# A change to a kernel

A Trainium2 kernel in raw Bass. Each change is traced through the code before it is run; then its result is given, and at the end why.

## The inputs

From the reference program:

~~~python
D_MODEL = 1024
BATCH = 1
SEQ = 128
DEPTH = 4
DEC_BATCH = 1
DEC_SEQ = 256
PAST_LEN = 128
GRID_W = 64
N_MIXERS = 4
Q_BLOCK = 128
RMS_EPS = 1e-6
ROPE_THETA = 10000.0
NEG_INF = -1e30
D_FF = 2816
FFN_RES = 0.5
N_MOD = 9
HEAD_DIM = 64
A_HEADS = 16
A_KV_HEADS = 4
A_WINDOW = 128
B_HEADS = 16
B_KV_HEADS = 4
C_HEADS = 16
C_Q_RANK = 384
C_KV_RANK = 256
C_NOPE = 64
C_ROPE = 32
C_V = 64
C_QK = C_NOPE + C_ROPE
D_HEADS = 16
NA_ROWS = 8
NA_COLS = 16
NA_QCOLS = 16
NA_KCOLS = 2 * NA_COLS
N_A = (DEPTH + 3) // 4
N_B = (DEPTH + 2) // 4
N_C = (DEPTH + 1) // 4
N_D = DEPTH // 4
kernel_name = 'hybrid_diffusion_interleaved_step'
~~~

The reference program's inputs, by name, type and shape:

~~~text
x_prompt: float32 [1, 128, 1024]
x_sample: float32 [1, 256, 1024]
cache_a_k: float32 [1, 1, 128, 4, 64]
cache_a_v: float32 [1, 1, 128, 4, 64]
cache_b_k: float32 [1, 1, 128, 4, 64]
cache_b_v: float32 [1, 1, 128, 4, 64]
cache_c_kv: float32 [1, 1, 128, 256]
cache_c_krope: float32 [1, 1, 128, 32]
cache_d_k: float32 [1, 1, 128, 16, 64]
cache_d_v: float32 [1, 1, 128, 16, 64]
c: float32 [1, 1024]
c_ctx: float32 [1024]
mod_w: float32 [4, 1024, 9216]
mod_b: float32 [4, 9216]
norm_ff1: float32 [4, 1024]
norm_mix: float32 [4, 1024]
norm_ff2: float32 [4, 1024]
ff1_w_gu: float32 [4, 1024, 5632]
ff1_w_down: float32 [4, 2816, 1024]
ff2_w_gu: float32 [4, 1024, 5632]
ff2_w_down: float32 [4, 2816, 1024]
a_w_qkv: float32 [1, 1024, 1536]
a_q_norm: float32 [1, 64]
a_k_norm: float32 [1, 64]
a_sink: float32 [1, 16]
a_w_o: float32 [1, 1024, 1024]
b_w_qkv: float32 [1, 1024, 1536]
b_q_norm: float32 [1, 64]
b_k_norm: float32 [1, 64]
b_w_o: float32 [1, 1024, 1024]
c_w_down: float32 [1, 1024, 672]
c_q_lnorm: float32 [1, 384]
c_kv_lnorm: float32 [1, 256]
c_w_uq: float32 [1, 384, 1536]
c_w_ukv: float32 [1, 256, 2048]
c_q_norm: float32 [1, 96]
c_k_norm: float32 [1, 96]
c_w_o: float32 [1, 1024, 1024]
d_w_qkv: float32 [1, 1024, 3072]
d_q_norm: float32 [1, 64]
d_k_norm: float32 [1, 64]
d_rpb: float32 [1, 16, 15, 31]
d_w_o: float32 [1, 1024, 1024]
~~~

## The kernel

This version passes the check below. Parts that the changes do not touch are left out, as marked.

~~~python
from contextlib import ExitStack
import numpy as np
import concourse.bass as bass
from concourse import mybir
ALU = mybir.AluOpType
ACT = mybir.ActivationFunctionType
AX = mybir.AxisListType
F32 = mybir.dt.float32
F32R = mybir.dt.float32r
P = 128
D = 1024
KD = D // P
N_CTX = 128
N_LAT = 256
N_TOK = N_CTX + N_LAT
TT = N_TOK // P
N_PAST = 128
# ... lines 18 to 21 left out
HD = 64
# ... lines 23 to 27 left out
C_Q_RANK, C_KV_RANK, C_ROPE, C_NOPE = 384, 256, 32, 64
KQ, KC = C_Q_RANK // P, C_KV_RANK // P
C_QK = C_NOPE + C_ROPE
# ... lines 31 to 35 left out
RMS_EPS = 1e-6
# ... lines 37 to 40 left out
GU_CHUNK = KD * 2 * P
DN_STEPS = KD
DN_CHUNK = KF * P
WO_STEPS = KD // 2
# ... lines 45 to 51 stand in the diff
C_UQ_W, C_UKV_W = 2 * C_QK, 2 * 2 * HD
C_UP_CHUNK = KQ * C_UQ_W + KC * C_UKV_W
SLOT = QKV_CHUNK
N_PART = 9
SLABS = ((0, 1), (2, 3, 4), (5, 6, 7), ())
SLAB_SLOTS = 4
# ... lines 58 to 64 stand in the diff
HPG = {"A": 4, "B": 4, "C": 2, "D": 2}
KVPG = {"A": 1, "B": 1, "C": 2, "D": 2}
def stage_kind(s):
    return "ABCD"[(s // 3) % 4] if s % 3 == 1 else "F"
def chunk_base():
    per = {"F": GU_STEPS + DN_STEPS, "A": 4 + WO_STEPS, "B": 4 + WO_STEPS,
           "C": 2 + 8 + WO_STEPS, "D": 8 + WO_STEPS}
    base = [0]
    for s in range(N_STAGE):
        assert base[-1] % 2 == 0
        base.append(base[-1] + per[stage_kind(s)])
    return base
CB = chunk_base()
def first_part(s):
# ... lines 79 to 84 stand in the diff
    def __init__(self, sem, start=0):
        self.sem, self.n, self.at = sem, start, {}
    def mark(self, key, times=1):
        self.at[key] = self.n
        self.n += times
    def after(self, key, i=0):
        return self.at[key] + i + 1
class Chain:
    def __init__(self, eng, s):
        self.eng, self.sem, self.base, self.per, self.i, self.local = eng, s, 0, 0, None, 0
# ... lines 95 to 97 left out
    def link(self, ins):
        ins.then_inc(self.sem, 1)
# ... lines 100 to 106 left out
def qkt_types(kind):
    if kind in "AB":
        return [("q", 0, P), ("q", 1, P), ("k", 0, P)]
    if kind == "D":
        return [("q", 0, P), ("k", 0, P)]
    return [("q", 0, C_QK), ("q", 1, C_QK), ("k", 0, C_QK), ("k", 1, C_QK)]
def build(nc, a, out):
    with ExitStack() as ctx:
        def sb(name, shape, dt=F32):
            return ctx.enter_context(nc.sbuf_tensor(name, shape, dt))[:]
        def sem(name):
            return ctx.enter_context(nc.semaphore(name))
        ps = ctx.enter_context(nc.psum_tensor("ps", [P, 8, 512], F32))[:]
        x = sb("x", [P, KD, N_TOK])
        h_hi = sb("h_hi", [P, KD, N_TOK], F32R)
        h_lo = sb("h_lo", [P, KD, N_TOK], F32R)
        w_raw = [sb(f"w_raw{i}", [P, SLOT]) for i in range(2)]
        w_hi, scaled = [], []
        for i in range(2):
            with ExitStack() as tail:
                tail.enter_context(nc.sbuf_tensor(f"w_hi{i}_chunk", [P, GU_CHUNK], F32R))
                scaled.append(tail.enter_context(nc.sbuf_tensor(f"scaled{i}", [P, D], F32))[:])
            w_hi.append(sb(f"w_hi{i}", [P, SLOT], F32R))
        w_lo = [sb(f"w_lo{i}", [P, SLOT], F32R) for i in range(2)]
# ... lines 131 to 151 left out
        w_split_hi = Count(sem("w_split_hi"))
        w_split_lo = Count(sem("w_split_lo"), 2)
        w_used = Count(sem("w_used"), 2)
        slab_scaled = sem("slab_scaled")
        slab_added = sem("slab_added")
        slab_summed = sem("slab_summed")
        part_turned = sem("part_turned")
        part_read = sem("part_read")
        act_ready = Count(sem("act_ready"), 2)
        x_updated = Count(sem("x_updated"), 2)
        sq_ready = Count(sem("sq_ready"))
        ssq_ready = Count(sem("ssq_ready"), 1)
        silu_ready = Count(sem("silu_ready"))
        act_hi_ready = Count(sem("act_hi_ready"))
        prod_ready = Count(sem("prod_ready"), 2)
        stats_made = Count(sem("stats_made"))
        ms_ready = Count(sem("ms_ready"))
        rstd_ready = Count(sem("rstd_ready"))
        diag_ready = Count(sem("diag_ready"))
        rbc_made = Count(sem("rbc_made"))
# ... lines 172 to 177 stand in the diff
        hrs_ready = Count(sem("hrs_ready"))
        qn_ready = Count(sem("qn_ready"))
        qkt_made = Count(sem("qkt_made"))
        qkt_ready = Count(sem("qkt_ready"))
        s_made = Count(sem("s_made"))
        max_ready = Count(sem("max_ready"))
        exp_ready = Count(sem("exp_ready"))
        pt_made = Count(sem("pt_made"))
        pt_ready = Count(sem("pt_ready"))
        o_made = Count(sem("o_made"))
        o_ready = Count(sem("o_ready"))
        ot_made = Count(sem("ot_made"))
        ot_hi_ready = Count(sem("ot_hi_ready"))
        ot_ready = Count(sem("ot_ready"))
        wo_half = Count(sem("wo_half"))
        c_raw_ready = sem("c_raw_ready")
        c_rstd_ready = Count(sem("c_rstd_ready"))
        kr_ready = Count(sem("kr_ready"))
        c_norm_ready = Count(sem("c_norm_ready"))
# ... lines 197 to 203 left out
        first_unit, kv_sent, n_kv = {}, {}, 0
        sq_ready.mark(-1, KD)
        ssq_ready.mark(-1, KD)
        for s in range(N_STAGE):
# ... lines 208 to 211 left out
            w_used.mark(s, n_chunks)
            if kind == "F":
                for c in (act_ready, silu_ready, act_hi_ready, prod_ready):
                    c.mark(s, GU_STEPS)
            else:
                first_unit[s] = s_made.n
                if kind == "C":
                    for key in ("ms", "kr", "cq"):
                        c_norm_ready.mark(key)
                    c_rstd_ready.mark("ms")
# ... lines 222 to 228 stand in the diff
                    qn_ready.mark((s, g))
                    types = len(qkt_types(kind))
                    qkt_made.mark((s, g), types)
                    qkt_ready.mark((s, g), types)
                    for u in range(len(units(kind))):
                        for c in (s_made, max_ready, exp_ready, pt_made, pt_ready, o_made, o_ready):
                            c.mark((s, g, u))
                    ot_made.mark((s, g))
                    ot_hi_ready.mark((s, g))
                    ot_ready.mark((s, g))
# ... lines 239 to 250 left out
        for kind in "FABCD":
# ... lines 252 to 329 left out
        for kind in "ABCD":
# ... lines 331 to 334 left out
        n_down = {"A": 0, "B": 0, "C": 2, "D": 0}
# ... lines 336 to 352 left out
        def added_to(part, k):
            return (KD - 1) * (part - 1) + k
# ... lines 355 to 477 left out
                            ins = pool.tensor_copy(v["cat"][:, :, h, C_NOPE:C_QK], v["kr"][:])
# ... lines 479 to 491 left out
        def _(pe):
# ... lines 493 to 503 left out
            def norm(s):
# ... lines 505 to 508 left out
                mm.then_inc(stats_made.sem, 1)
# ... lines 510 to 512 left out
            def gu_first(s):
                pe.wait_ge(w_split_lo.sem, w_split_lo.after(s, 0))
                w = [q[0][:, 0:GU_CHUNK].rearrange("p (k u c) -> p k u c", k=KD, u=2) for q in (w_hi, w_lo)]
                for k in range(KD):
                    pe.wait_ge(h_ready.sem, h_ready.after(s, k))
                    for u in range(2):
                        for i, (lh, rh) in enumerate(((w[0], h_hi), (w[0], h_lo), (w[1], h_hi))):
                            mm = pe.matmul(ps[:, u, 0:N_TOK], lh[:, k, u, :], rh[:, k, :],
                                           start=(k == 0 and i == 0), stop=(k == KD - 1 and i == 2))
                mm.then_inc(w_used.sem, 1)
            def gu_step(s, j, par):
                pe.wait_ge(w_split_hi.sem, w_split_hi.after(s, j))
# ... lines 525 to 531 left out
                pe.wait_ge(w_split_lo.sem, w_split_lo.after(s, j))
                for u in range(2):
                    for k in range(KD):
                        mm = pe.matmul(ps[:, 2 * par + u, 0:N_TOK], w[1][:, k, u, :], h_hi[:, k, :],
                                       start=False, stop=(k == KD - 1))
                mm.then_inc(w_used.sem, 1)
            def dn_step(s, m, par, first=False):
                c = GU_STEPS + m
                pe.wait_ge(w_split_hi.sem, w_split_hi.after(s, c))
# ... lines 541 to 544 left out
                for k in range(KF):
                    if first and k >= KF - 2:
                        pe.wait_ge(act_ready.sem, act_ready.after(s, k))
                    for y in (act_hi, act_lo):
                        pe.matmul(ps[:, par, 0:N_TOK], w_hi[par][:, k * P:(k + 1) * P],
                                  y[:, k * N_TOK:(k + 1) * N_TOK], start=(k == 0 and y is act_hi), stop=False)
                pe.wait_ge(w_split_lo.sem, w_split_lo.after(s, c))
                for k in range(KF):
                    mm = pe.matmul(ps[:, par, 0:N_TOK], w_lo[par][:, k * P:(k + 1) * P],
                                   act_hi[:, k * N_TOK:(k + 1) * N_TOK], start=False, stop=(k == KF - 1))
                mm.then_inc(w_used.sem, 1)
            def split_product(bank, cols, left, right, n, rows=P):
                for k in range(n):
                    for i, (lh, rh) in enumerate(((0, 0), (0, 1), (1, 0))):
# ... lines 559 to 611 stand in the diff
                        col = n + (2 if what == "k" else 0)
                        for t in range(4 if what == "k" else TT):
                            mm = pe.transpose(ps[0:w, bank, t * P:(t + 1) * P], v["cat"][:, t, col, :], ident[:])
                    else:
                        at = n * P if what == "q" else HPG[kind] * HD
                        for t in range(TT):
                            mm = pe.transpose(ps[:, bank, t * P:(t + 1) * P], v["qn"][:, t, at:at + P], ident[:])
                    mm.then_inc(qkt_made.sem, 1)
            def scores(s, g, u, uu):
# ... lines 621 to 633 stand in the diff
                for h in heads:
                    if kind == "C":
                        q = v["qt"][0:C_QK, h, t * P:(t + 1) * P]
# ... lines 637 to 641 left out
                    if what == "ctx":
                        mm = pe.matmul(ps[:, bank, h * P:(h + 1) * P], q, k[:, 0:P], start=True, stop=True)
                        if kind != "C" and h == HPG[kind] - 2:
                            chain.link(mm)
                    elif kind == "C":
                        mm = pe.matmul(ps[:, bank, 0:N_LAT + N_PAST], q, k[:, P:P + N_LAT + N_PAST],
                                       start=True, stop=True)
                    else:
                        cache = v["ck"][half, g, :]
                        pe.matmul(ps[:, bank, 0:N_LAT], q, k[:, P:P + N_LAT], start=True, stop=True)
                        mm = pe.matmul(ps[:, bank, N_LAT:N_LAT + N_PAST], q, cache, start=True, stop=True)
                mm.then_inc(s_made.sem, 1)
            def turn_p(s, g, u, uu):
# ... lines 655 to 661 stand in the diff
                                      tiles[kind]["p"][uu % 3][:, n * P:(n + 1) * P], ident[:])
                mm.then_inc(pt_made.sem, 1)
            def values(s, g, u, uu):
                kind = stage_kind(s)
                v = tiles[kind]
                what, h, t = units(kind)[u]
                pt, bank = v["pt"][uu % 2], B_O[uu % 2]
                pe.wait_ge(pt_ready.sem, pt_ready.after((s, g, u)))
                if u >= 2:
                    pe.wait_ge(o_ready.sem, o_ready.at[(s, g, u)] - 1)
                elif g >= 1:
                    pe.wait_ge(ot_ready.sem, ot_ready.after((s, g - 1)))
                def val(t, h):
# ... lines 675 to 681 left out
                    return v["raw"][g % 2][:, t, at:at + HD]
                if what == "ctx":
                    for h in range(HPG[kind]):
                        mm = pe.matmul(ps[:, bank, h * HD:(h + 1) * HD], pt[:, h * P:(h + 1) * P], val(0, h),
                                       start=True, stop=True)
                else:
                    for n in range(3):
                        mm = pe.matmul(ps[:, bank, 0:HD], pt[:, n * P:(n + 1) * P], val(n + 1, h),
                                       start=(n == 0), stop=(n == 2))
                mm.then_inc(o_made.sem, 1)
# ... lines 692 to 699 stand in the diff
                                          tiles[kind]["o"][:, t, n * P:(n + 1) * P], ident[:])
                mm.then_inc(ot_made.sem, 1)
            def compress(s):
                v = tiles["C"]
                for c in range(2):
                    w = C_DOWN_COLS[c]
                    pe.wait_ge(w_split_hi.sem, w_split_hi.after(s, c))
                    pe.wait_ge(w_split_lo.sem, w_split_lo.after(s, c))
                    if c == 0:
                        for k in range(KD):
                            pe.wait_ge(h_ready.sem, h_ready.after(s, k))
                            for t in range(TT):
                                for i, (lh, rh) in enumerate(((h_hi, w_hi), (h_hi, w_lo), (h_lo, w_hi))):
                                    mm = pe.matmul(ps[:, C_BANKS[0][t], 0:w], lh[:, k, t * P:(t + 1) * P],
                                                   rh[0][:, k * w:(k + 1) * w],
                                                   start=(k == 0 and i == 0), stop=(k == KD - 1 and i == 2))
                        mm.then_inc(w_used.sem, 1)
                        continue
                    for t in range(TT):
                        mm = split_product(
# ... lines 720 to 722 left out
                    mm.then_inc(w_used.sem, 1)
                pe.wait_ge(c_norm_ready.sem, c_norm_ready.after("cq"))
                for n in range(KQ + KC):
                    for t in range(TT):
                        mm = pe.transpose(ps[:, CT_BANKS[n], t * P:(t + 1) * P],
                                          v["cdn"][:, t, n * P:(n + 1) * P], ident[:])
                    mm.then_inc(c_t_made, 1)
                pe.wait_ge(c_t_ready, KQ + KC + 1)
# ... lines 731 to 735 left out
            for s in range(N_STAGE):
# ... lines 737 to 757 left out
                            dn_step(s, i + par, par)
                    continue
                n_g, n_u = GROUPS[kind], len(units(kind))
# ... lines 761 to 782 stand in the diff
                    n = n_down[kind] + n_g + c
                    par = n % 2
                    pe.wait_ge(w_split_hi.sem, w_split_hi.after(s, n))
                    pe.wait_ge(w_split_lo.sem, w_split_lo.after(s, n))
                    for b in range(2):
                        pe.wait_ge(x_updated.sem, x_updated.at[s] + 2 * c + b - 1)
                        at = lambda k: slice(k * 2 * P + b * P, k * 2 * P + (b + 1) * P)
                        mm = split_product(b, (0, N_TOK),
                                           lambda i, k: (w_hi, w_lo)[i][par][:, at(k)],
                                           lambda i, k: (v["oT_hi"], v["oT_lo"])[i][:, k, :], KD)
                        mm.then_inc(wo_half.sem if b == 0 else w_used.sem, 1)
        @block.scalar
        def _(act):
            chain = Chain(act, act_step)
            def split_hi(n, par, w):
                act.wait_ge(w_landed[par], landed(n))
                act.wait_ge(w_used.sem, n + par + 1)
                act.activation(w_hi[par][:, 0:w], w_raw[par][:, 0:w], ACT.Copy).then_inc(w_split_hi.sem, 1)
            def modulated_hi(s, k):
                act.wait_ge(xr_ready.sem, xr_ready.after(s, k))
                shift = mod[:, 3 * KD * (s % 3) + k, :]
                act.activation(h_hi[:, k, 0:P], tmp[k % 2][:, 0:P], ACT.Identity, bias=shift[:, 0:1])
# ... lines 805 to 811 stand in the diff
                act.activation(sums[:, 0, :] if k == 0 else scaled[k % 2][:], w, ACT.Copy,
                               scale=cond[:, k, 0:1]).then_inc(slab_scaled, 1)
            def square(s, m, par):
                act.wait_ge(x_updated.sem, x_updated.after(s, m))
                act.activation(sq[par][:], x[:, m, :] if isinstance(m, int) else
                               x[:, bass.ds(m, 1), :].rearrange("p o t -> p (o t)"),
                               ACT.Square).then_inc(sq_ready.sem, 1)
            def gu_step(s, j, par, w_next, part=None, slabs=()):
# ... lines 820 to 825 left out
                act.wait_ge(w_used.sem, w_used.after(s, j))
                act.activation(sil[par][:], ps[:, 2 * par, 0:N_TOK], ACT.Silu).then_inc(silu_ready.sem, 1)
                act.wait_ge(prod_ready.sem, prod_ready.after(s, j))
                act.activation(act_hi[:, bass.ds(j * N_TOK, N_TOK)], prod[par][:],
                               ACT.Copy).then_inc(act_hi_ready.sem, 1)
                scale_next(slabs[2:])
            def dn_step(s, m, par, w_next):
# ... lines 833 to 859 stand in the diff
                for i, (what, n, w) in enumerate(qkt_types(kind)):
                    act.wait_ge(qkt_made.sem, qkt_made.after((s, g), i))
                    dst = v["kt" if what == "k" else "qt"][0:w, n if what == "q" or kind == "C" else 0, :]
                    act.activation(dst, ps[0:w, QKT_BANKS[i], 0:dst.shape[1]], ACT.Copy).then_inc(qkt_ready.sem, 1)
            def probabilities(s, g, u, uu):
                kind = stage_kind(s)
                v = tiles[kind]
                what, h, t = units(kind)[u]
                st, p = v["stat"], v["p"][uu % 3]
                act.wait_ge(max_ready.sem, max_ready.after((s, g, u)))
                if uu >= 3 and uu - 3 >= first_unit[s]:
                    act.wait_ge(pt_made.sem, pt_made.at[(s, g, u)] - 2)
# ... lines 872 to 878 stand in the diff
                    ins = act.activation(st[:, uu % 3, 3, 0:n], st[:, uu % 3, 3, 0:n], ACT.Exp)
                ins.then_inc(exp_ready.sem, 1)
            def p_copy(s, g, u, uu):
                kind = stage_kind(s)
                what, _, _ = units(kind)[u]
                w = P * (HPG[kind] if what == "ctx" else 3)
                act.wait_ge(pt_made.sem, pt_made.after((s, g, u)))
                if uu - 2 >= first_unit[s]:
                    act.wait_ge(o_made.sem, o_made.at[(s, g, u)] - 1)
                act.activation(tiles[kind]["pt"][uu % 2][:, 0:w], ps[:, B_PT[uu % 2], 0:w],
                               ACT.Copy).then_inc(pt_ready.sem, 1)
            def o_hi(s, g):
                kind = stage_kind(s)
                v = tiles[kind]
                act.wait_ge(ot_made.sem, ot_made.after((s, g)))
                for n in range(HPG[kind] // 2):
                    ins = act.activation(v["oT_hi"][:, g * HPG[kind] // 2 + n, :], ps[:, B_O[n], 0:N_TOK], ACT.Copy)
                ins.then_inc(ot_hi_ready.sem, 1)
            def compress(s):
                v = tiles["C"]
                for c in range(2):
                    split_hi(CB[s] + 2 * c, 1 - c, width(s, c + 1))
                    act.wait_ge(w_used.sem, w_used.after(s, c))
# ... lines 902 to 909 left out
                for n in range(KQ + KC):
                    act.wait_ge(c_t_made, n + 1)
                    dst = v["cqT_hi"][:, n, :] if n < KQ else v["ckT_hi"][:, n - KQ, 0:N_TOK]
                    act.activation(dst, ps[:, CT_BANKS[n], 0:N_TOK], ACT.Copy).then_inc(c_hi_ready, 1)
                act.wait_ge(mixer_in, n_loads["C"])
                act.activation(v["ckT_hi"][:, :, N_TOK:N_TOK + N_PAST], v["cache"][:], ACT.Copy).then_inc(c_hi_ready, 1)
            def squares():
                for m in range(KD):
                    if m >= 2:
                        act.wait_ge(ssq_ready.sem, ssq_ready.after(-1, m - 2))
                    act.activation(sq[m % 2][:], x[:, m, :], ACT.Square).then_inc(sq_ready.sem, 1)
# ... lines 921 to 934 left out
            for s in range(N_STAGE):
# ... lines 936 to 938 left out
                if kind == "F":
# ... lines 940 to 953 left out
                    act.wait_ge(slab_added, added_to(first_part(s) + n_parts(s) - 1, KD - 1))
# ... lines 955 to 962 left out
                n_g, n_u, nd = GROUPS[kind], len(units(kind)), n_down[kind]
                def split_chunk(c):
                    if width(s, c):
                        split_hi(CB[s] + c - c % 2, c % 2, width(s, c))
# ... lines 967 to 987 stand in the diff
                        square(s, 2 * c + b, b)
        @block.vector
        def _(dve):
            chain = Chain(dve, dve_step)
            for c in (w_split_lo, prod_ready, act_ready, x_updated):
                dve.sem_inc(c.sem, 2)
            dve.sem_inc(ssq_ready.sem, 1)
            def split_lo(n, par, w):
                dve.wait_ge(w_split_hi.sem, n + par + 1)
                dve.tensor_tensor(w_lo[par][:, 0:w], w_raw[par][:, 0:w], w_hi[par][:, 0:w],
                                  ALU.subtract).then_inc(w_split_lo.sem, 1)
            def modulation(part, n):
# ... lines 1000 to 1002 left out
                for i in range(n):
# ... lines 1004 to 1008 left out
                                                            op0=ALU.add, op1=ALU.mult))
                    if (part + i) % 3 == 2 and stage_kind(q) == "F":
                        chain.link(dve.tensor_scalar(z, z, FFN_RES, None, ALU.mult))
# ... lines 1012 to 1018 stand in the diff
                        ins = dve.tensor_scalar(sums[:, c, :], w, cond[:, k, c:c + 1], None, ALU.mult)
                    else:
                        ins = dve.scalar_tensor_tensor(out=sums[:, c, :], in0=w, scalar=cond[:, k, c:c + 1],
                                                       in1=sums[:, c, :], op0=ALU.mult, op1=ALU.add)
                ins.then_inc(slab_summed, 1)
            def sum_partitions(part, at):
                dve.wait_ge(part_turned, part + 1)
# ... lines 1026 to 1028 left out
            def norm(s):
# ... lines 1030 to 1038 left out
                def low(k):
                    dve.wait_ge(h_hi_ready.sem, h_hi_ready.after(s, k))
                    for c, (i, j) in enumerate(((0, P), (P, N_TOK))):
                        ins = dve.scalar_tensor_tensor(out=h_lo[:, k, i:j], in0=tmp[k % 2][:, i:j],
                                                       scalar=m[:, k, c:c + 1], in1=h_hi[:, k, i:j],
                                                       op0=ALU.add, op1=ALU.subtract)
                    ins.then_inc(h_ready.sem, 1)
                for k in range(KD):
# ... lines 1047 to 1049 left out
                    for c, (i, j) in enumerate(((0, P), (P, N_TOK))):
                        ins = dve.scalar_tensor_tensor(out=tmp[k % 2][:, i:j], in0=x[:, k, i:j],
                                                       scalar=m[:, KD + k, c:c + 1], in1=ps[:, B_NORM, i:j],
                                                       op0=ALU.mult, op1=ALU.mult)
                    ins.then_inc(xr_ready.sem, 1)
# ... lines 1055 to 1060 left out
            def residual(s, m, bank, done, val):
# ... lines 1062 to 1071 left out
                ins.then_inc(x_updated.sem, 1)
# ... lines 1073 to 1114 left out
            def head_norm(s, g):
# ... lines 1116 to 1118 left out
                if kind == "C":
# ... lines 1120 to 1134 left out
                    for t in (1, 2):
# ... lines 1136 to 1151 left out
                        else:
                            ins.then_inc(qn_ready.sem, 1)
# ... lines 1154 to 1157 left out
                nrm = v["nrm"].rearrange("p t (h d) -> p t h d", h=nh)
# ... lines 1159 to 1162 left out
                raw = v["raw"][g % 2][:, :, 0:nh * HD].rearrange("p t (h d) -> p t h d", h=nh)
# ... lines 1164 to 1170 left out
                    dve.tensor_tensor(qn[:], v["nrm"][:], v["g"][:].unsqueeze(1).to_broadcast([P, TT, nh * HD]),
                                      ALU.mult).then_inc(qn_ready.sem, 1)
                    yield
                    return
                chain.link(dve.tensor_tensor(qn[:, 0, 0:nh * HD], v["nrm"][:, 0, :], v["g"][:], ALU.mult))
# ... lines 1176 to 1193 left out
                                                    in1=v["mask"][:].unsqueeze(1).to_broadcast([P, 12, GRID_W]),
                                                    op0=ALU.mult, op1=ALU.add))
            def maximum(s, g, u, uu):
# ... lines 1197 to 1203 stand in the diff
                if kind == "A" and what == "lat":
                    blk = ps[:, bank, (2 - t) * P:(3 - t) * P]
                    chain.link(dve.tensor_tensor(blk, blk, v["mask"][:, t - 1, :], ALU.add))
                if kind == "D" and what == "lat":
                    blk = ps[:, bank, 0:N_LAT].rearrange("p (r c) -> p r c", c=GRID_W)
# ... lines 1209 to 1224 left out
            def o_copy(s, g, u, uu):
# ... lines 1226 to 1228 left out
                st = v["stat"][:, uu % 3]
# ... lines 1230 to 1235 left out
                dve.tensor_tensor(dst, o, r.unsqueeze(2).to_broadcast([P, n, HD]), ALU.mult).then_inc(o_ready.sem, 1)
            def inverse(s, g, u, uu):
# ... lines 1238 to 1240 left out
                st = v["stat"][:, uu % 3]
                n = HPG[kind] if what == "ctx" else 1
                dve.wait_ge(exp_ready.sem, exp_ready.after((s, g, u)))
# ... lines 1244 to 1246 left out
            def o_lo(s, g):
                kind = stage_kind(s)
                v = tiles[kind]
                dve.wait_ge(ot_hi_ready.sem, ot_hi_ready.after((s, g)))
                for n in range(HPG[kind] // 2):
                    k = g * HPG[kind] // 2 + n
                    ins = dve.tensor_tensor(v["oT_lo"][:, k, :], ps[:, B_O[n], 0:N_TOK], v["oT_hi"][:, k, :],
                                            ALU.subtract)
                ins.then_inc(ot_ready.sem, 1)
            def compress(s):
                v = tiles["C"]
# ... lines 1258 to 1280 left out
                dve.tensor_tensor(v["ckT_lo"][:, :, N_TOK:N_TOK + N_PAST], v["cache"][:],
                                  v["ckT_hi"][:, :, N_TOK:N_TOK + N_PAST], ALU.subtract).then_inc(c_t_ready, 1)
# ... lines 1283 to 1302 left out
            for s in range(N_STAGE):
# ... lines 1304 to 1337 left out
                n_g, n_u, nd = GROUPS[kind], len(units(kind)), n_down[kind]
                def split_chunk(c):
                    if width(s, c):
                        split_lo(CB[s] + c - c % 2, c % 2, width(s, c))
                mixer_constants(s)
                if kind == "C":
                    compress(s)
                split_chunk(nd + 1)
# ... lines 1346 to 1370 stand in the diff
                        m = 2 * c + b
                        if b == 0:
                            residual(s, m, b, wo_half.sem, wo_half.after(s, c))
                        else:
                            residual(s, m, b, w_used.sem, w_used.after(s, nd + n_g + c))
                        add_squares(s, m, b)
def kernel(**inputs):
# ... lines 1378 to 1399 left out
    def qkv(w, heads, kv_heads, groups):
        w = w.reshape(KD, P, -1)
        nq, nk = heads * HD, kv_heads * HD
        parts = [w[:, :, i:i + n].reshape(KD, P, groups, n // groups)
                 for i, n in ((0, nq), (nq, nk), (nq + nk, nk))]
        return np.concatenate(parts, axis=3).transpose(2, 1, 0, 3).reshape(groups, P, QKV_CHUNK)
# ... lines 1406 to 1416 left out
    for kind in "ab":
# ... lines 1418 to 1457 left out
    arrays, ins = {}, {}
# ... lines 1459 to 1461 left out
        ins[name] = nc.dram_tensor(f"in_{name}", v.shape, F32, kind="ExternalInput").ap()
# ... lines 1463 to 1473 left out
~~~

## The check

Each version is built for the chip and then run in the instruction-level simulator with its race detector on. The run must end, and the outputs must be finite and agree with the reference within bounds. A version can fail by a data race, a semaphore race, a deadlock, NaN or inf, wrong values, a read of memory that it has not written, or a refusal by the build. The simulator fills memory that was never written with NaN and refuses most reads of bytes that still belong to an earlier tile. The race detector takes semaphore waits and drains, with what follows from them, as order. Queue order serves between TensorE's matmuls and transposes, except in the row-tile case below; on another engine it does not order a compute instruction's write after an earlier compute instruction's read, whatever the distance. It also counts as data races, when nothing orders them, two engines on one PSUM bank and 32-partition quadrant, reads included; two matmuls from different row tiles of one tiling mode into one bank and quadrant; and two Pool instructions in which different Q7 cores both read or both write the same 16 partitions, the cores being counted from each operand's start partition. A wait on an engine's compute instruction covers its earlier compute instructions. Most reads of SBUF or PSUM bytes last written under another tensor's name are refused, padding included.

## Change 1, to the kernel above

~~~diff
--- before.py
+++ after.py
@@ -45,7 +45,7 @@
 WO_CHUNK = KD * 2 * P
 QKV_W = 384
 QKV_CHUNK = KD * QKV_W
-QKT_BANKS = (6, 7, 5, 3)
+QKT_BANKS = (2, 4, 0, 1)
 C_BANKS = ((0, 1, 2), (3, 6, 7))
 CT_BANKS = (0, 1, 2, 3, 5)
 C_DOWN_COLS = (C_Q_RANK, C_KV_RANK + C_ROPE)
@@ -58,7 +58,8 @@
 BOOT_BATCH, BOOT_SLOTS = 4, 4
 B_NORM = 3
 B_PART = 4
-B_S = (0, 1, 2)
+B_S = (0, 1)
+B_P = (2, 4)
 B_O = (3, 5)
 B_PT = (6, 7)
 GROUPS = {"A": 4, "B": 4, "C": 8, "D": 8}
@@ -79,6 +80,10 @@
     return N_PART * (s // 3) + (3 if s % 3 == 0 else 8)
 def n_parts(s):
     return 5 if s % 3 == 0 else 4 if s + 1 < N_STAGE else 1
+def proj_tiles(kind):
+    return 4 if kind == "C" else TT
+def proj_bank(g, t):
+    return t if g == 0 else B_P[t % 2]
 def units(kind):
     return [("ctx", None, 0)] + [("lat", h, t) for h in range(HPG[kind]) for t in (1, 2)]
 class Count:
@@ -172,6 +177,7 @@
         xr_ready = Count(sem("xr_ready"))
         h_hi_ready = Count(sem("h_hi_ready"))
         h_ready = Count(sem("h_ready"))
+        proj_made = Count(sem("proj_made"))
         raw_ready = Count(sem("raw_ready"))
         rsq_ready = Count(sem("rsq_ready"))
         hms_ready = Count(sem("hms_ready"))
@@ -222,7 +228,8 @@
                 for g in range(GROUPS[kind]):
                     if kind == "C":
                         kr_ready.mark((s, g))
-                    raw_ready.mark((s, g))
+                    proj_made.mark((s, g), proj_tiles(kind) - 1)
+                    raw_ready.mark((s, g), proj_tiles(kind))
                     rsq_ready.mark((s, g))
                     hms_ready.mark((s, g))
                     hrs_ready.mark((s, g))
@@ -559,53 +566,52 @@
                         mm = pe.matmul(ps[0:rows, bank, cols[0]:cols[1]], left(lh, k), right(rh, k),
                                        start=(k == 0 and i == 0), stop=(k == n - 1 and i == 2))
                 return mm
-            def projection(s, g):
+            def project(s, g, t, k):
                 kind = stage_kind(s)
                 v = tiles[kind]
+                par = (n_down[kind] + g) % 2
+                rh = (w_hi[par], w_lo[par])
+                if kind != "C":
+                    parts = [((h_hi, h_lo), 0, QKV_W, 0, KD)]
+                else:
+                    parts = [((v["ckT_hi"], v["ckT_lo"]), KQ * C_UQ_W, C_UKV_W, C_UQ_W, KC)]
+                    if t < TT:
+                        parts = [((v["cqT_hi"], v["cqT_lo"]), 0, C_UQ_W, 0, KQ)] + parts
+                for lh, at, w, col, n in parts:
+                    for k1 in range(n) if k is None else (k,):
+                        for i, (x1, x2) in enumerate(((0, 0), (0, 1), (1, 0))):
+                            mm = pe.matmul(ps[:, proj_bank(g, t), col:col + w], lh[x1][:, k1, t * P:(t + 1) * P],
+                                           rh[x2][:, at + k1 * w:at + (k1 + 1) * w],
+                                           start=(k1 == 0 and i == 0), stop=(k1 == n - 1 and i == 2))
+                if k is None or k == KD - 1:
+                    mm.then_inc(*((w_used.sem, 1) if t == proj_tiles(kind) - 1 else (proj_made.sem, 1)))
+            def projection(s, g, t):
+                kind = stage_kind(s)
                 c = n_down[kind] + g
-                par = c % 2
+                if t == 0:
+                    pe.wait_ge(w_split_hi.sem, w_split_hi.after(s, c))
+                    pe.wait_ge(w_split_lo.sem, w_split_lo.after(s, c))
+                if t >= 2:
+                    pe.wait_ge(raw_ready.sem, raw_ready.after((s, g), t - 2))
+                else:
+                    pe.wait_ge(raw_ready.sem, raw_ready.after((s, g - 1), proj_tiles(kind) - 1))
+                project(s, g, t, None)
+            def first_projection(s):
+                kind = stage_kind(s)
+                c = n_down[kind]
                 pe.wait_ge(w_split_hi.sem, w_split_hi.after(s, c))
                 pe.wait_ge(w_split_lo.sem, w_split_lo.after(s, c))
-                if g >= 2:
-                    pe.wait_ge(exp_ready.sem, exp_ready.after((s, g - 2, len(units(kind)) - 1)))
-                    pe.wait_ge(ot_ready.sem, ot_ready.after((s, g - 2)))
-                if g >= 1:
-                    pe.wait_ge(raw_ready.sem, raw_ready.after((s, g - 1)))
-                    pe.wait_ge(qkt_ready.sem, qkt_ready.after((s, g - 1), len(qkt_types(kind)) - 1))
-                if kind != "C" and g == 0:
-                    for k in range(KD):
+                for k in (None,) if kind == "C" else range(KD):
+                    if k is not None:
                         pe.wait_ge(h_ready.sem, h_ready.after(s, k))
-                        for t in range(TT):
-                            for i, (lh, rh) in enumerate(((h_hi, w_hi), (h_hi, w_lo), (h_lo, w_hi))):
-                                mm = pe.matmul(ps[:, t, 0:QKV_W], lh[:, k, t * P:(t + 1) * P],
-                                               rh[par][:, k * QKV_W:(k + 1) * QKV_W],
-                                               start=(k == 0 and i == 0), stop=(k == KD - 1 and i == 2))
-                elif kind != "C":
-                    for t in range(TT):
-                        mm = split_product(
-                            t, (0, QKV_W),
-                            lambda i, k: (h_hi, h_lo)[i][:, k, t * P:(t + 1) * P],
-                            lambda i, k: (w_hi, w_lo)[i][par][:, k * QKV_W:(k + 1) * QKV_W], KD)
-                else:
-                    for t in range(4):
-                        if t < TT:
-                            split_product(
-                                t, (0, C_UQ_W),
-                                lambda i, k: (v["cqT_hi"], v["cqT_lo"])[i][:, k, t * P:(t + 1) * P],
-                                lambda i, k: (w_hi, w_lo)[i][par][:, k * C_UQ_W:(k + 1) * C_UQ_W], KQ)
-                        at = KQ * C_UQ_W
-                        mm = split_product(
-                            t, (C_UQ_W, C_UQ_W + C_UKV_W),
-                            lambda i, k: (v["ckT_hi"], v["ckT_lo"])[i][:, k, t * P:(t + 1) * P],
-                            lambda i, k: (w_hi, w_lo)[i][par][:, at + k * C_UKV_W:at + (k + 1) * C_UKV_W], KC)
-                mm.then_inc(w_used.sem, 1)
+                    for t in range(proj_tiles(kind)):
+                        project(s, 0, t, k)
             def turn_qk(s, g):
                 kind = stage_kind(s)
                 v = tiles[kind]
                 pe.wait_ge(qn_ready.sem, qn_ready.after((s, g)))
                 if g >= 1:
-                    n = len(units(kind))
-                    pe.wait_ge(o_ready.sem, o_ready.after((s, g - 1, n - 1)))
+                    pe.wait_ge(exp_ready.sem, exp_ready.after((s, g - 1, len(units(kind)) - 1)))
                 for i, (what, n, w) in enumerate(qkt_types(kind)):
                     bank = QKT_BANKS[i]
                     if kind == "C":
@@ -621,13 +627,11 @@
                 kind = stage_kind(s)
                 v = tiles[kind]
                 what, h, t = units(kind)[u]
-                bank = B_S[uu % 3]
+                bank = B_S[uu % 2]
                 if u == 0:
                     pe.wait_ge(qkt_ready.sem, qkt_ready.after((s, g), len(qkt_types(kind)) - 1))
-                if uu >= 3:
-                    pe.wait_ge(exp_ready.sem, exp_ready.at[(s, g, u)] - 2)
-                if g + 1 < GROUPS[kind]:
-                    pe.wait_ge(raw_ready.sem, raw_ready.after((s, g + 1)))
+                if uu - 2 >= first_unit[s]:
+                    pe.wait_ge(exp_ready.sem, exp_ready.at[(s, g, u)] - 1)
                 heads = (h,)
                 if what == "ctx":
                     heads = sorted(range(HPG[kind]), key=lambda h: h % 2)
@@ -655,7 +659,7 @@
                 kind = stage_kind(s)
                 what, _, _ = units(kind)[u]
                 pe.wait_ge(exp_ready.sem, exp_ready.after((s, g, u)))
-                if u >= 2:
+                if uu - 2 >= first_unit[s]:
                     pe.wait_ge(pt_ready.sem, pt_ready.at[(s, g, u)] - 1)
                 for n in range(HPG[kind] if what == "ctx" else 3):
                     mm = pe.transpose(ps[:, B_PT[uu % 2], n * P:(n + 1) * P],
@@ -692,8 +696,6 @@
             def turn_o(s, g):
                 kind = stage_kind(s)
                 pe.wait_ge(o_ready.sem, o_ready.after((s, g, len(units(kind)) - 1)))
-                if g + 1 < GROUPS[kind]:
-                    pe.wait_ge(qkt_ready.sem, qkt_ready.after((s, g + 1), len(qkt_types(kind)) - 1))
                 for n in range(HPG[kind] // 2):
                     for t in range(TT):
                         mm = pe.transpose(ps[:, B_O[n], t * P:(t + 1) * P],
@@ -761,22 +763,28 @@
                 pe.wait_ge(mixer_in, n_loads[kind])
                 if kind == "C":
                     compress(s)
-                projection(s, 0)
+                first_projection(s)
                 turn_qk(s, 0)
                 for g in range(n_g):
-                    if g + 1 < n_g:
-                        projection(s, g + 1)
+                    more = g + 1 < n_g
                     for u in range(n_u + 3):
+                        if u == n_u + 1 and more:
+                            turn_qk(s, g + 1)
                         if u < n_u:
                             scores(s, g, u, uu + u)
+                        if u == 1 and g >= 1:
+                            turn_o(s, g - 1)
+                        if u < 2 and more:
+                            projection(s, g + 1, u)
                         if 2 <= u < n_u + 2:
                             turn_p(s, g, u - 2, uu + u - 2)
+                        if u == 2 and more:
+                            for t in range(2, proj_tiles(kind)):
+                                projection(s, g + 1, t)
                         if u >= 3:
                             values(s, g, u - 3, uu + u - 3)
                     uu += n_u
-                    if g + 1 < n_g:
-                        turn_qk(s, g + 1)
-                    turn_o(s, g)
+                turn_o(s, n_g - 1)
                 pe.wait_ge(ot_ready.sem, ot_ready.after((s, n_g - 1)))
                 v = tiles[kind]
                 for c in range(WO_STEPS):
@@ -805,7 +813,11 @@
                 act.activation(h_hi[:, k, P:N_TOK], tmp[k % 2][:, P:N_TOK], ACT.Identity,
                                bias=shift[:, 1:2]).then_inc(h_hi_ready.sem, 1)
             def scale_slab(part, k, w, sums):
-                if k == 0:
+                if k == 0 and isinstance(part, int) and part < 3:
+                    if part == 2:
+                        act.wait_ge(part_turned, 1)
+                        act.wait_ge(slab_added, added_to(1, KD - 1))
+                elif k == 0:
                     act.wait_ge(part_turned, part)
                 elif k > 2:
                     act.wait_ge(slab_added, added_to(part, k - 2))
@@ -833,27 +845,35 @@
                 if w_next:
                     split_hi(CB[s] + GU_STEPS + m + 1 - (1 - par), 1 - par, w_next)
                 square(s, m, par)
-            def raw(s, g):
+            def raw(s, g, t):
                 kind = stage_kind(s)
                 v = tiles[kind]
-                act.wait_ge(w_used.sem, w_used.after(s, n_down[kind] + g))
-                if g >= 2 and kind != "C":
+                last = t == proj_tiles(kind) - 1
+                if last:
+                    act.wait_ge(w_used.sem, w_used.after(s, n_down[kind] + g))
+                else:
+                    act.wait_ge(proj_made.sem, proj_made.after((s, g), t))
+                if t == 0 and g >= 2 and kind != "C":
                     act.wait_ge(kv_out, kv_sent[s, g - 1])
+                bank = ps[:, proj_bank(g, t), :]
                 if kind != "C":
                     nn = (HPG[kind] + KVPG[kind]) * HD
-                    act.activation(v["raw"][g % 2][:], ps[:, 0:TT, 0:QKV_W], ACT.Copy).then_inc(raw_ready.sem, 1)
-                    act.wait_ge(raw_ready.sem, raw_ready.after((s, g)))
-                    act.activation(v["nrm"][:], v["raw"][g % 2][:, :, 0:nn], ACT.Square).then_inc(rsq_ready.sem, 1)
+                    act.activation(v["raw"][g % 2][:, t, :], bank[:, 0:QKV_W], ACT.Copy).then_inc(raw_ready.sem, 1)
+                    if last:
+                        act.wait_ge(raw_ready.sem, raw_ready.after((s, g), t))
+                        act.activation(v["nrm"][:], v["raw"][g % 2][:, :, 0:nn], ACT.Square).then_inc(rsq_ready.sem, 1)
                     return
-                act.wait_ge(kr_ready.sem, kr_ready.after((s, g)))
-                kv = ps[:, 0:4, C_UQ_W:C_UQ_W + C_UKV_W].rearrange("p t (h x d) -> p t h x d", h=2, x=2)
-                act.activation(v["cat"][:, 0:TT, 0:2, :].rearrange("p t h d -> p t (h d)"),
-                               ps[:, 0:TT, 0:C_UQ_W], ACT.Copy)
-                act.activation(v["v"][g % 2].rearrange("p t (h d) -> p t h d", h=2), kv[:, :, :, 1, :], ACT.Copy)
-                act.activation(v["cat"][:, :, 2:4, 0:C_NOPE], kv[:, :, :, 0, :], ACT.Copy).then_inc(raw_ready.sem, 1)
-                act.wait_ge(raw_ready.sem, raw_ready.after((s, g)))
-                act.activation(v["sqc"][:, 0:TT, 0:2, :], v["cat"][:, 0:TT, 0:2, :], ACT.Square)
-                act.activation(v["sqc"][:, :, 2:4, :], v["cat"][:, :, 2:4, :], ACT.Square).then_inc(rsq_ready.sem, 1)
+                if t == 0:
+                    act.wait_ge(kr_ready.sem, kr_ready.after((s, g)))
+                kv = bank[:, C_UQ_W:C_UQ_W + C_UKV_W].rearrange("p (h x d) -> p h x d", h=2, x=2)
+                if t < TT:
+                    act.activation(v["cat"][:, t, 0:2, :].rearrange("p h d -> p (h d)"), bank[:, 0:C_UQ_W], ACT.Copy)
+                act.activation(v["v"][g % 2][:, t, :].rearrange("p (h d) -> p h d", h=2), kv[:, :, 1, :], ACT.Copy)
+                act.activation(v["cat"][:, t, 2:4, 0:C_NOPE], kv[:, :, 0, :], ACT.Copy).then_inc(raw_ready.sem, 1)
+                if last:
+                    act.wait_ge(raw_ready.sem, raw_ready.after((s, g), t))
+                    act.activation(v["sqc"][:, 0:TT, 0:2, :], v["cat"][:, 0:TT, 0:2, :], ACT.Square)
+                    act.activation(v["sqc"][:, :, 2:4, :], v["cat"][:, :, 2:4, :], ACT.Square).then_inc(rsq_ready.sem, 1)
             def qk_copies(s, g):
                 kind = stage_kind(s)
                 v = tiles[kind]
@@ -872,7 +892,7 @@
                 n = HPG[kind] if what == "ctx" else 1
                 w = P if what == "ctx" else N_LAT + N_PAST
                 for i in range(n):
-                    ins = act.activation(p[:, i * w:(i + 1) * w], ps[:, B_S[uu % 3], i * w:(i + 1) * w], ACT.Exp,
+                    ins = act.activation(p[:, i * w:(i + 1) * w], ps[:, B_S[uu % 2], i * w:(i + 1) * w], ACT.Exp,
                                          bias=st[:, uu % 3, 1, i:i + 1], scale=scale_of[kind],
                                          accum_out=st[:, uu % 3, 2, i:i + 1])
                 if kind == "A":
@@ -967,21 +987,29 @@
                 if kind == "C":
                     compress(s)
                 split_chunk(nd + 1)
-                raw(s, 0)
+                for t in range(proj_tiles(kind)):
+                    raw(s, 0, t)
                 qk_copies(s, 0)
                 for g in range(n_g):
-                    if g + 1 < n_g:
-                        split_chunk(nd + g + 2)
-                        raw(s, g + 1)
+                    more = g + 1 < n_g
                     for u in range(n_u + 2):
+                        if u == n_u + 1 and more:
+                            qk_copies(s, g + 1)
                         if u < n_u:
                             probabilities(s, g, u, uu + u)
+                        if u == 1 and g >= 1:
+                            o_hi(s, g - 1)
+                        if u < 2 and more:
+                            raw(s, g + 1, u)
+                        if u == 1 and more:
+                            split_chunk(nd + g + 2)
                         if u >= 2:
                             p_copy(s, g, u - 2, uu + u - 2)
+                        if u == 2 and more:
+                            for t in range(2, proj_tiles(kind)):
+                                raw(s, g + 1, t)
                     uu += n_u
-                    if g + 1 < n_g:
-                        qk_copies(s, g + 1)
-                    o_hi(s, g)
+                o_hi(s, n_g - 1)
                 for c in range(WO_STEPS):
                     split_chunk(nd + n_g + c + 1)
                     for b in range(2):
@@ -1012,7 +1040,10 @@
             def sum_slab(part, k, w, sums, kinds=(1,)):
                 if k > 0:
                     dve.wait_ge(slab_summed, summed_to(part, k - 1))
-                elif not isinstance(part, int) or part > 0:
+                elif isinstance(part, int) and part < 3:
+                    if part == 2:
+                        dve.wait_ge(part_turned, 1)
+                else:
                     dve.wait_ge(part_turned, part)
                 for c in kinds:
                     if k == 0:
@@ -1197,7 +1228,7 @@
                 kind = stage_kind(s)
                 v = tiles[kind]
                 what, h, t = units(kind)[u]
-                bank, st = B_S[uu % 3], v["stat"]
+                bank, st = B_S[uu % 2], v["stat"]
                 dve.wait_ge(s_made.sem, s_made.after((s, g, u)))
                 n = HPG[kind] if what == "ctx" else 1
                 w = P if what == "ctx" else N_LAT + N_PAST
@@ -1346,25 +1377,28 @@
                 for _ in head_norm(s, 0):
                     pass
                 for g in range(n_g):
-                    ahead = iter(())
-                    if g + 1 < n_g:
-                        split_chunk(nd + g + 2)
-                        ahead = head_norm(s, g + 1)
+                    more = g + 1 < n_g
+                    ahead = head_norm(s, g + 1) if more else iter(())
                     if kind == "D":
                         head_bias(s, g)
                     for u in range(n_u + 3):
+                        if u == n_u + 1:
+                            for _ in ahead:
+                                pass
                         if u < n_u:
                             maximum(s, g, u, uu + u)
+                        if u == 1 and g >= 1:
+                            o_lo(s, g - 1)
                         if 1 <= u <= n_u:
                             inverse(s, g, u - 1, uu + u - 1)
                         if u >= 3:
                             o_copy(s, g, u - 3, uu + u - 3)
-                        if u >= 1:
+                        if u == 2 and more:
+                            split_chunk(nd + g + 2)
+                        if u >= 3:
                             next(ahead, None)
-                    for _ in ahead:
-                        pass
                     uu += n_u
-                    o_lo(s, g)
+                o_lo(s, n_g - 1)
                 for c in range(WO_STEPS):
                     split_chunk(nd + n_g + c + 1)
                     for b in range(2):
~~~

### Trace

1. Hunks in order.
- `QKT_BANKS` becomes (2, 4, 0, 1). `B_S` shrinks to (0, 1), and `B_P = (2, 4)` is new.
- `proj_tiles` gives 4 for C, else 3. `proj_bank` gives bank t at g == 0, else 2 or 4.
- New semaphore `proj_made`. `raw_ready` is marked once per tile.
- PE: `project`, `projection(s, g, t)` and `first_projection` replace the whole-group projection. Waits change in `turn_qk`, `scores`, `turn_p` and `turn_o`, and the main loop is reordered.
- ACT: `scale_slab` loosens its waits for parts 0..2. `raw` goes per tile, scores use `B_S[uu % 2]`, and the loop is reordered.
- DVE: `sum_slab` is loosened likewise, `maximum` uses `uu % 2`, and the loop is reordered.

2. `project` operands. For A, B and D: 8 k-steps, three hi/lo products, columns 0:384. For C: cq in columns 0:192 with KQ=3, ck in 192:448 with KC=2; both fit one 512-word bank. The second group's `start` clears the bank's written bits. The Trainium skill's PSUM page says `first_mm` clears bits and not data, and the cq group is complete by then, so its sums stand. Tile 3 of C skips cq and reads `ckT` columns 384:512, which exist because the cache fills N_TOK:N_TOK+N_PAST.

3. Do the increments match the marks? With tiles t = 0, 1, 2 the first two raise `proj_made` and t = 2 raises `w_used`: 2 marks and one chunk. For C it is 3 and one. In `first_projection` the k loop raises them only at `k == KD - 1`, in t order; C raises them with k None. `raw` raises `raw_ready` once per tile, as marked. The counts agree.

4. Banks 0 and 1 under scores. Unit uu reuses the bank of uu-2; `exp_ready.at[(s, g, u)] - 1` is reached once unit uu-2 is done. For uu = 5 it waits for 4, so units 0..3 are done. DVE's work on that bank precedes `max_ready`, which ACT awaits before its exp. For the first two units of a stage the guard is off, but u == 0 waits for the last `qkt_ready`, which covers ACT's raw copies of banks 0..2 too.

5. Can `turn_qk` overwrite live scores? C uses banks 0 and 1, A and B bank 0. For g+1 it waits `exp_ready.after((s, g-1, len(units(kind)) - 1))` in its own numbering, the last unit of the running group, so both score banks have been read. Banks 2 and 4 were read by `raw` of the same group; that leads to `rsq_ready`, the head norm and `qn_ready`, which PE awaits.

6. Bank 4 was only `B_PART`. Part numbering puts parts into F stages (`first_part`, `n_parts`). Before a mixer, DVE's read of the last part precedes head_norm(s, 0) on DVE's queue, and a wait on `qn_ready` covers earlier DVE instructions. On the way out PE has waited for the last `qkt_ready` on ACT, after every raw read of bank 4.

7. Projection of g+1 into banks 2 and 4. t = 0 comes at u = 0 after scores(s, g, 0), whose `qkt_ready` wait shows the QK copies left both banks. t = 1 follows on the same PE queue. t = 2 returns to bank 2 and waits `raw_ready.after((s, g), 0)`; C's t = 3 waits index 1. Each bank's reader has ended.

8. `turn_o(s, g-1)` now sits at u == 1 of group g. It writes B_O after the last `o_ready` of g-1. values(g, 0) at u = 3 and values(g, 1) wait `ot_ready` of g-1, so o_lo has read the banks. Can o_copy(g, 0) overwrite `v["o"]` while it is being transposed? It is fed by values(g, 0), issued on PE after turn_o; the `o_made` wait covers those reads. That closes the moved reader.

9. B_PT. QK transposes no longer use 6 and 7, and reuse across groups now waits for `pt_ready.at - 1`; the condition changed from `u >= 2` to `uu - 2 >= first_unit[s]` gives it. For n_u = 5, unit 5 (g = 1, u = 0) takes bank 7 from unit 3 and waits for count 4. Correct.

10. SBUF buffers under the new order.
- `raw[(g+1) % 2]` was read by values of g-1; PE issued those before the projection of g+1, and ACT waits `proj_made` from it. The kv DMA is guarded at t == 0 by the `kv_out` wait, as before.
- `cat` is rewritten after turn_qk(g), again through `proj_made`. ACT's wait on `kr_ready` stays at t == 0.
- `nrm` and `sqc` are written after the `w_used` wait and ACT's self-wait on `raw_ready`, so all tiles have landed.
- `qt` and `kt` are rewritten after `qkt_made` of g+1, later than every score of g.

11. Deadlock, middle group with n_u = 5. At u = 0 PE issues scores(0) and projection 0; ACT does exp(0) and raw 0. At u = 1 PE does scores(1), turn_o, projection 1; ACT does exp(1), o_hi, raw 1, split; DVE does max(1), o_lo. At u = 2 PE needs exp(0), then projection 2 needs raw 0; DVE splits low after ACT's u = 1 split. At u = 6 PE waits for `qn_ready`; DVE drains `ahead` first, having passed u = 5 where o_copy(2) needs values(2), issued by PE at u = 5. ACT at u = 6 takes QK copies before p_copy(4), while PE turns QK before P. No cycle. The chunk split at u == 1 is nd+g+2 and needs `w_used` of projection g, already done. At the last group nothing is split; the WO chunk was split at n_g-2.

12. Boot waits. Part 1 starts with no wait, and part 2 waits `part_turned` 1 and seven adds of part 1. `added_to(1, 7)` is 7, so `scaled[1]` and `scaled[0]` are free for part 2. This is safe if parts 0 and 2 share one `sums` and part 1 has another; with one buffer, part 1 would overwrite what PE reads. The call sites are left out. `sums` is a parameter, and waiting on part 0's turn fits two alternating buffers. Part 3 onward waits for all earlier turns.

13. Could a left-out reader wait on `raw_ready.after((s, g))`, which now means tile 0 only? The kv DMA and Pool lines are left out; a context-only copy would need just tile 0. Open, unproved. On DVE, head_norm follows `rsq_ready` by its naming, raised after all tiles.

14. Into WO: `ot_ready` of the last group follows o_hi on ACT, hence all exp reads of banks 0 and 1. `turn_o(s, n_g - 1)`, o_hi and o_lo all moved after the loop together.

15. Weighing. The printed lines give every bank and buffer an order. The riskiest new access is turn_qk's write into score banks 0 and 1, closed by `exp_ready.after((s, g - 1, len(units(kind)) - 1))`. What is left is a possible race in unseen code: the boot `sums` buffers, or a tile-0 `raw_ready` wait. The forecast is a pass, with a data race as the alternative.

Verdict before the run: it passes the check (chance of passing: 74 in 100).

### Result

The version passed the check.

## Why change 1 passed

A near version failed with a data race:

~~~text
RaceCondition: Single-core race (core 0)
WRITE(scaled1) without proper synchronization with prior op READ(scaled1) which is Pool instruction #14, but this WRITE is only synchronized with Pool instructions through #12.
Prior Instruction I-1596 :  PL TensorTensor wait:S[slab_added]>=6 out=[dt.float32@w_raw1_set:[[3072, 128], [1, 1024]]] in=[dt.float32@w_raw1_set:[[3072, 128], [1, 1024]], dt.float32@scaled1_set:[[1024, 128], [1, 1024]]] op=AluOpType.add  update:S[slab_added]++1
[cut]
~~~

From that version to this one:

~~~diff
--- before.py
+++ after.py
@@ -817,4 +817,5 @@
                     if part == 2:
                         act.wait_ge(part_turned, 1)
+                        act.wait_ge(slab_added, added_to(1, KD - 1))
                 elif k == 0:
                     act.wait_ge(part_turned, part)
~~~

The weakest place is the boot path in `scale_slab`. Slab k = 0 goes straight into `sums`; k = 1 to 7 go to `scaled[k % 2]`, which Pool adds in. The ACT write has its own wait only for `k > 2`, so slabs 1 and 2 lean on whatever the part waited for at k = 0.

The old k = 0 wait was `act.wait_ge(part_turned, part)`, the turns of all earlier parts. For part 2 it meant part 1 had been turned and, with that, added. The change lowers this to `act.wait_ge(part_turned, 1)`, which says nothing of part 1's adds. The line that replaces the lost order is `act.wait_ge(slab_added, added_to(1, KD - 1))`, which is 7 × 0 + 7 = 7.

The near version lacks only that line. Its message names the Pool add that waits `slab_added>=6`, part 1's seventh, as the reader of `scaled1`. ACT's last wait in part 1, at k = 7, is `added_to(1, 5)` = 5, which fits "only synchronized with Pool instructions through #12" against #14. The writer is cut from the message; it is likely part 2's k = 1 slab. The rule comes from the check as stated and the message: a write needs semaphore waits or drains, with what follows from them, to order it after another engine's earlier read.

On a chip. No chip run of this version is shown, and a pass in the simulator leaves that open.

The trace in hindsight. The forecast was right. Step 12 decided it: it computes `added_to(1, 7)` as 7 and concludes that both `scaled` buffers are free for part 2, which is the line the near version lacks.

One number is false, without effect. Step 9 says a unit with n_u = 5 "waits for count 4"; n_u = 5 belongs to C and D, and A and B have already marked 36 units each, so for the first C stage the wait is 72 + 5 - 1 = 76. The bank, 7, is still right.

Step 12's two alternating `sums` buffers and step 13's unseen `raw_ready` readers rested on left-out lines. The pass settles both for the simulator. Step 6 also leaned on left-out DVE lines.

To carry over. When a change loosens a part's first wait, list every scratch buffer that the old wait also protected, and check that the slabs with no wait of their own (here k = 1 and 2) still follow the last reader of each.
